# Top-k threshold search split between VectorE and ScalarE, with a two-stage bit search and a looser arena placement rule

A Trainium2 kernel in Tile, reviewed for correctness before it was run.

## The reference

~~~python
import math
import jax, jax.numpy as jnp
from jax import lax
import numpy as np
D_MODEL = 1024
BATCH = 1
SEQ = 1024
DEPTH = 1
CHUNK = 64
EPS = 1e-6
ATT_HEADS = 8
ATT_KV_HEADS = 2
ATT_HEAD_DIM = 64
IDX_HEADS = 8
IDX_HEAD_DIM = 64
TOPK_MAX = 256
Q_BLOCK = 128
MLSTM_HEADS = 4
MLSTM_QK_DIM = 64
MLSTM_V_DIM = 128
CONV_WIDTH = 4
MIX_A = ATT_HEADS * ATT_HEAD_DIM
MIX_B = MLSTM_HEADS * MLSTM_V_DIM
D_FF = 2816
SPLIT_WIDTHS = (
    ATT_HEADS * ATT_HEAD_DIM,
    ATT_KV_HEADS * ATT_HEAD_DIM,
    ATT_KV_HEADS * ATT_HEAD_DIM,
    IDX_HEADS * IDX_HEAD_DIM,
    IDX_HEAD_DIM,
    IDX_HEADS,
    MIX_B,
    MIX_B,
    MLSTM_HEADS,
    MLSTM_HEADS,
    MIX_B,
    D_MODEL,
    D_MODEL,
)
D_IN = sum(SPLIT_WIDTHS)
kernel_name = "hybrid_dsa_mlstm_macaron_block"
def rms_norm(x, g):
    xf = x.astype(jnp.float32)
    y = xf * lax.rsqrt(jnp.mean(xf * xf, axis=-1, keepdims=True) + EPS)
    return (y * g.astype(jnp.float32)).astype(x.dtype)
def swiglu_ffn(x, g, w_gate, w_up, w_down):
    h = rms_norm(x, g)
    return (jax.nn.silu(h @ w_gate) * (h @ w_up)) @ w_down
def split_columns(p):
    parts, off = [], 0
    for w in SPLIT_WIDTHS:
        parts.append(p[..., off:off + w])
        off += w
    return parts
def dsa_attention(q, k, v, iq, ik, iw):
    B, S = q.shape[0], q.shape[1]
    k_sel = min(TOPK_MAX, S // 4)
    nb = S // Q_BLOCK
    reps = ATT_HEADS // ATT_KV_HEADS
    idx_scale = (IDX_HEAD_DIM ** -0.5) * (IDX_HEADS ** -0.5)
    att_scale = ATT_HEAD_DIM ** -0.5
    key_pos = jnp.arange(S)
    qb = q.reshape(B, nb, Q_BLOCK, ATT_KV_HEADS, reps, ATT_HEAD_DIM).transpose(1, 0, 2, 3, 4, 5)
    iqb = iq.reshape(B, nb, Q_BLOCK, IDX_HEADS, IDX_HEAD_DIM).transpose(1, 0, 2, 3, 4)
    iwb = iw.reshape(B, nb, Q_BLOCK, IDX_HEADS).transpose(1, 0, 2, 3)
    ids = jnp.arange(nb, dtype=jnp.int32)
    def block(args):
        q_blk, iq_blk, iw_blk, bi = args
        t = bi * Q_BLOCK + jnp.arange(Q_BLOCK)
        logits = jnp.einsum('bqhd,bsd->bqhs', iq_blk, ik)
        score = jnp.einsum('bqhs,bqh->bqs', jax.nn.relu(logits), iw_blk).astype(jnp.float32) * idx_scale
        limit = (t // CHUNK + 1) * CHUNK
        allowed = key_pos[None, :] < limit[:, None]
        score = jnp.where(allowed[None], score, -jnp.inf)
        top_s, top_i = lax.top_k(score, k_sel)
        valid = jnp.isfinite(top_s)
        kg = jax.vmap(lambda kb, ib: kb[ib])(k, top_i)
        vg = jax.vmap(lambda vb, ib: vb[ib])(v, top_i)
        s = jnp.einsum('bqgrd,bqkgd->bqgrk', q_blk, kg).astype(jnp.float32) * att_scale
        s = jnp.where(valid[:, :, None, None, :], s, -jnp.inf)
        p = jax.nn.softmax(s, axis=-1).astype(vg.dtype)
        return jnp.einsum('bqgrk,bqkgd->bqgrd', p, vg)
    o = lax.map(block, (qb, iqb, iwb, ids))
    return o.transpose(1, 0, 2, 3, 4, 5).reshape(B, S, MIX_A)
def mlstm_branch(xm, vm, ig, fg, o_pre, conv_w, conv_b, w_mq, w_mk, b_i, b_f, head_g):
    B, S, _ = xm.shape
    H, L = MLSTM_HEADS, CHUNK
    nc = S // L
    xpad = jnp.pad(xm, ((0, 0), (CONV_WIDTH - 1, 0), (0, 0)))
    xc = conv_b + xpad[:, 0:S] * conv_w[0]
    for j in range(1, CONV_WIDTH):
        xc = xc + xpad[:, j:j + S] * conv_w[j]
    xc = jax.nn.silu(xc).reshape(B, S, H, MLSTM_V_DIM)
    q = jnp.einsum('bshc,hcd->bshd', xc, w_mq).astype(jnp.float32) * (MLSTM_QK_DIM ** -0.5)
    k = jnp.einsum('bshc,hcd->bshd', xc, w_mk).astype(jnp.float32)
    v = vm.reshape(B, S, H, MLSTM_V_DIM).astype(jnp.float32)
    log_i = (ig + b_i).astype(jnp.float32)
    log_f = jax.nn.log_sigmoid((fg + b_f).astype(jnp.float32))
    def to_chunks(a):
        a = a.reshape((B, nc, L) + a.shape[2:])
        perm = (1, 0, 3, 2) + tuple(range(4, a.ndim))
        return a.transpose(perm)
    tril = jnp.tril(jnp.ones((L, L), dtype=bool))
    def step(carry, inp):
        C, n, m = carry
        qc, kc, vc, ic, fc = inp
        b = jnp.cumsum(fc, axis=-1)
        D = b[..., :, None] - b[..., None, :] + ic[..., None, :]
        D = jnp.where(tril, D, -jnp.inf)
        inter = b + m[..., None]
        m_t = jnp.maximum(jnp.max(D, axis=-1), inter)
        W = jnp.einsum('bhtd,bhsd->bhts', qc, kc) * jnp.exp(D - m_t[..., None])
        w_int = jnp.exp(inter - m_t)
        num = jnp.einsum('bhts,bhsv->bhtv', W, vc) + w_int[..., None] * jnp.einsum('bhtd,bhdv->bhtv', qc, C)
        den = jnp.sum(W, axis=-1) + w_int * jnp.einsum('bhtd,bhd->bht', qc, n)
        h = num / jnp.maximum(jnp.abs(den), jnp.exp(-m_t))[..., None]
        bL = b[..., -1]
        wk = bL[..., None] - b + ic
        m_new = jnp.maximum(bL + m, jnp.max(wk, axis=-1))
        ws = jnp.exp(wk - m_new[..., None])
        wc = jnp.exp(bL + m - m_new)
        C_new = wc[..., None, None] * C + jnp.einsum('bhs,bhsd,bhsv->bhdv', ws, kc, vc)
        n_new = wc[..., None] * n + jnp.einsum('bhs,bhsd->bhd', ws, kc)
        return (C_new, n_new, m_new), h
    init = (jnp.zeros((B, H, MLSTM_QK_DIM, MLSTM_V_DIM), jnp.float32),
            jnp.zeros((B, H, MLSTM_QK_DIM), jnp.float32),
            jnp.zeros((B, H), jnp.float32))
    _, hs = lax.scan(step, init, (to_chunks(q), to_chunks(k), to_chunks(v), to_chunks(log_i), to_chunks(log_f)))
    h = hs.transpose(1, 0, 3, 2, 4).reshape(B, S, H, MLSTM_V_DIM)
    h = rms_norm(h, head_g.reshape(H, MLSTM_V_DIM)).reshape(B, S, MIX_B).astype(xm.dtype)
    return h * jax.nn.sigmoid(o_pre)
def setup_inputs(seed: int = 0) -> dict:
    key = jax.random.key(seed)
    ks = jax.random.split(key, 32)
    f32 = jnp.float32
    def nrm(k, shape, fan_in):
        return jax.random.normal(k, shape, f32) * (fan_in ** -0.5)
    def gain(k, shape):
        return 1.0 + 0.02 * jax.random.normal(k, shape, f32)
    Ld = DEPTH
    return {
        "x": jax.random.normal(ks[0], (BATCH, SEQ, D_MODEL), f32),
        "ffn1_norm": gain(ks[1], (Ld, D_MODEL)),
        "ffn1_w_gate": nrm(ks[2], (Ld, D_MODEL, D_FF), D_MODEL),
        "ffn1_w_up": nrm(ks[3], (Ld, D_MODEL, D_FF), D_MODEL),
        "ffn1_w_down": nrm(ks[4], (Ld, D_FF, D_MODEL), D_FF),
        "mix_norm": gain(ks[5], (Ld, D_MODEL)),
        "w_in": nrm(ks[6], (Ld, D_MODEL, D_IN), D_MODEL),
        "q_norm": gain(ks[7], (Ld, ATT_HEAD_DIM)),
        "k_norm": gain(ks[8], (Ld, ATT_HEAD_DIM)),
        "idx_k_norm": gain(ks[9], (Ld, IDX_HEAD_DIM)),
        "conv_w": nrm(ks[10], (Ld, CONV_WIDTH, MIX_B), CONV_WIDTH),
        "conv_b": 0.02 * jax.random.normal(ks[11], (Ld, MIX_B), f32),
        "w_mq": nrm(ks[12], (Ld, MLSTM_HEADS, MLSTM_V_DIM, MLSTM_QK_DIM), MLSTM_V_DIM),
        "w_mk": nrm(ks[13], (Ld, MLSTM_HEADS, MLSTM_V_DIM, MLSTM_QK_DIM), MLSTM_V_DIM),
        "b_i": 0.1 * jax.random.normal(ks[14], (Ld, MLSTM_HEADS), f32),
        "b_f": 3.0 + 0.1 * jax.random.normal(ks[15], (Ld, MLSTM_HEADS), f32),
        "m_head_norm": gain(ks[16], (Ld, MIX_B)),
        "w_proj_a": nrm(ks[17], (Ld, MIX_A, D_MODEL), MIX_A),
        "w_proj_b": nrm(ks[18], (Ld, MIX_B, D_MODEL), MIX_B),
        "w_out": nrm(ks[19], (Ld, D_MODEL, D_MODEL), D_MODEL),
        "ffn2_norm": gain(ks[20], (Ld, D_MODEL)),
        "ffn2_w_gate": nrm(ks[21], (Ld, D_MODEL, D_FF), D_MODEL),
        "ffn2_w_up": nrm(ks[22], (Ld, D_MODEL, D_FF), D_MODEL),
        "ffn2_w_down": nrm(ks[23], (Ld, D_FF, D_MODEL), D_FF),
    }
def reference(x, ffn1_norm, ffn1_w_gate, ffn1_w_up, ffn1_w_down, mix_norm, w_in,
              q_norm, k_norm, idx_k_norm, conv_w, conv_b, w_mq, w_mk, b_i, b_f,
              m_head_norm, w_proj_a, w_proj_b, w_out, ffn2_norm, ffn2_w_gate,
              ffn2_w_up, ffn2_w_down):
    B, S, _ = x.shape
    for l in range(DEPTH):
        x = x + 0.5 * swiglu_ffn(x, ffn1_norm[l], ffn1_w_gate[l], ffn1_w_up[l], ffn1_w_down[l])
        h = rms_norm(x, mix_norm[l])
        (aq, ak, av, iq, ik, iw, mx, mv, mi, mf, mo, ga, gb) = split_columns(h @ w_in[l])
        q = rms_norm(aq.reshape(B, S, ATT_HEADS, ATT_HEAD_DIM), q_norm[l])
        k = rms_norm(ak.reshape(B, S, ATT_KV_HEADS, ATT_HEAD_DIM), k_norm[l])
        v = av.reshape(B, S, ATT_KV_HEADS, ATT_HEAD_DIM)
        iq = iq.reshape(B, S, IDX_HEADS, IDX_HEAD_DIM)
        ik = rms_norm(ik, idx_k_norm[l])
        ya = dsa_attention(q, k, v, iq, ik, iw)
        yb = mlstm_branch(mx, mv, mi, mf, mo, conv_w[l], conv_b[l], w_mq[l], w_mk[l],
                          b_i[l], b_f[l], m_head_norm[l])
        merged = jax.nn.sigmoid(ga) * (ya @ w_proj_a[l]) + jax.nn.sigmoid(gb) * (yb @ w_proj_b[l])
        x = x + merged @ w_out[l]
        x = x + 0.5 * swiglu_ffn(x, ffn2_norm[l], ffn2_w_gate[l], ffn2_w_up[l], ffn2_w_down[l])
    return x
_drawn_inputs = setup_inputs
def setup_inputs(seed=0):
    import zlib
    import numpy as np
    out = dict(_drawn_inputs(seed))
    spreads = {}
    factors = {'ffn1_norm': 4.987,
     'mix_norm': 3.802,
     'q_norm': 25.15,
     'k_norm': 27.347,
     'idx_k_norm': 25.042,
     'conv_b': 5.701,
     'b_i': 64.0,
     'b_f': 64.0,
     'm_head_norm': 49.567,
     'ffn2_norm': 23.388}
    for name, (base, spread) in spreads.items():
        noise = np.random.default_rng([zlib.crc32(name.encode()), seed]).standard_normal(out[name].shape)
        drawn = base * np.exp(spread * noise) if base else spread * noise
        out[name] = __import__('jax').numpy.asarray(drawn.astype(out[name].dtype))
    for name, factor in factors.items():
        out[name] = (out[name] * factor).astype(out[name].dtype)
    return out
~~~

## The kernel before

This version passed the check below.

Parts that the change does not touch are left out, as marked.

~~~python
from contextlib import nullcontext
from types import SimpleNamespace
import concourse.bass as bass
import concourse.tile as tile
from concourse import mybir
from concourse.masks import make_identity
F32 = mybir.dt.float32
F32R = mybir.dt.float32r
BF16 = mybir.dt.bfloat16
I32 = mybir.dt.int32
AF = mybir.ActivationFunctionType
ALU = mybir.AluOpType
AX = mybir.AxisListType
PSUM = bass.MemoryType.PSUM
DRAM = bass.MemoryType.DRAM
P = 128
S = 1024
D = 1024
FF = 2816
EPS = 1e-6
NEG = -1e30
LOW = -3e38
TOPK = 256
RATE = {"in": 1, "v": 1, "scan": 2, "out": 1, "b": 1, "q": 1}
LEAD = 2
PACE = 1.2
ROOM = 13000
FILL_SCORES, FILL_SCAN, FILL_ATTN = 2, (1, 2, 1, 2, 2, 2, 2, 2), 6
SCORES_FILL, FIRST_FILL, ATTN_FILL = (lambda b: 0.2 * b), 2, 0.55
AQ, AK, AV, IQ, IK, IW = 0, 512, 640, 768, 1280, 1344
MX, MV, MI, MO, GA, GB = 1352, 1864, 2376, 2384, 2896, 3920
PAGE = 1024
PAGES = {"raw": 4, "gate": 1, "plain": 8, "round": 6, "more": 2, "side": 6, "swap": 8, "h0": 8, "h1": 8}
UNIT = 64
class Buf:
    clock = 1
    def __init__(self, seg, off, n):
        self.seg, self.off, self.n = seg, off, n
        self.f = seg.t[:, off:off + n]
        self.r = self.f.bitcast(F32R)
    def part(self, off, n):
        return Buf(self.seg, self.off + off, n)
    def free(self):
        u = self.seg.used
        for j in range(self.off // UNIT, self.off // UNIT - (-self.n // UNIT)):
            assert u[j]
            u[j] = False
            self.seg.freed[j] = Buf.clock
        Buf.clock += 1
class Segment:
    def __init__(self, pool, tag, pages):
        self.t = pool.tile([P, pages * PAGE], F32, name=tag, tag=tag, bufs=1)
        self.used = [False] * (pages * PAGE // UNIT)
        self.freed = [Buf.clock] * len(self.used)
        self.tag = tag
    def find(self, n, keep):
        k = -(-n // UNIT)
        best = None
        for i in range(0, len(self.used) - k + 1, 8 if k >= 8 and not keep else 1):
            if not any(self.used[i:i + k]):
                age = 0 if keep else max(self.freed[i:i + k])
                if best is None or age < best[0]:
                    best = (age, i)
                    if not age:
                        break
        return best
    def alloc(self, n, keep=False, at=None):
        at = at or self.find(n, keep)
        if at is None:
            return None
        for j in range(at[1], at[1] - (-n // UNIT)):
            self.used[j] = True
        return Buf(self, at[1] * UNIT, n)
class Arena:
    def __init__(self, *segs):
        self.segs = list(segs)
    def alloc(self, n, keep=False, soft=False):
        best = None
        for seg in self.segs:
            at = seg.find(n, keep)
            if at and (best is None or at[0] < best[1][0]):
                best = (seg, at)
        if best:
            return best[0].alloc(n, keep, best[1])
        if soft:
            return None
        raise MemoryError(f"{n} columns; used {[sum(s.used) * UNIT for s in self.segs]}")
class Weights:
    def __init__(self, k, ahead_load, ahead_split):
        self.k, self.items = k, []
        self.al, self.asp = ahead_load, ahead_split
        self.raw, self.ready = {}, {}
        self.nl = self.ns = self.i = 0
    def add(self, n, load):
        self.items.append((n, load))
    def _load(self):
        n, load = self.items[self.nl]
        b = self.k.own["raw"].alloc(n, False)
        if b:
            load(b.f)
            self.raw[self.nl] = b
            self.nl += 1
        return b
    def _split(self):
        k, j = self.k, self.ns
        raw = self.raw[j]
        hi = k.rr.alloc(raw.n, soft=True)
        lo = hi and k.rr.alloc(raw.n, soft=True)
        if not lo:
            if hi:
                hi.free()
# ... lines 112 to 119 left out
    def prime(self, load=None, split=None):
        n = len(self.items)
        load, split = (a if b is None else b for a, b in ((self.al, load), (self.asp, split)))
        while self.nl < min(n, self.i + load) and self._load():
            pass
        while self.ns < min(self.nl, self.i + split) and self._split():
            pass
        assert self.ns >= min(self.i, n), "no room for the next weights"
# ... lines 128 to 132 left out
ORDER = (0, 1, 5, 4, 6, 2, 3)
SEQ = [(p, q) for p in (0, 1) for q in ORDER[:2]] + [(p, q) for p in (0, 1) for q in ORDER[2:]]
SEQ += [(p, q) for p in range(2, 11) for q in ORDER]
MAKE = {0: (0, 1), 1: (5,), 2: (4,), 4: (6,), 5: (2,), 6: (3,)}
DOWN_ORDER = (0, 4, 5, 6, 2, 3, 1)
class Pairs:
    LOOK = 6
# ... lines 140 to 160 left out
    def _prep(self):
        k, v = self.k, self.k.nc.vector
        p, q, m = self.jobs[self.np]
        ahead = p == 1 and q < 2
        if ahead and (q, m) not in self.early:
            return False
        need = {0: (0,), 1: (1,), 3: (1,), 2: (1,), 4: ()}.get(q, (0, 1))
        if not ahead and any((p, m, h) not in self.raw for h in need):
            return False
        hi = k.rr.alloc(512, soft=True)
        lo = hi and k.rr.alloc(512, soft=True)
        n = {5: 2, 6: 1}.get(q, 0)
        tmp = [k.ar.alloc(512, soft=True) for _ in range(n)]
        if not lo or not all(tmp):
            for b in [hi, lo] + tmp:
                if b:
                    b.free()
            return False
        part = lambda h, y: self.raw[p, m, h].f.rearrange("p (k c) -> p k c", k=4)[:, :, y * P:y * P + P]
        a11, a12, a21, a22 = (part(h, y) if h in need and not ahead else None for y in range(2) for h in range(2))
        sq = lambda b: b.f.rearrange("p (k c) -> p k c", k=4)
        done = []
        if ahead:
# ... lines 184 to 196 left out
        elif q == 2:
            s2 = self.sums.pop((p, m))[1]
            v.tensor_tensor(sq(s2), a12, sq(s2), ALU.subtract)
            src, done = sq(s2), [s2]
        else:
            src = {0: a11, 1: a12, 3: a22}[q]
            if q == 3:
# ... lines 204 to 211 left out
    def prime(self):
        while self.nl < len(self.loads) and self._load():
            pass
        while self.np < min(len(self.jobs), self.i + self.LOOK) and self._prep():
            pass
    def get(self):
# ... lines 218 to 222 left out
class Down:
    LOOK = 4
    HOMES = {"11": ("h0",), "12": ("h1",), "22": ("raw", "more"), "21": ("h0",)}
    def __init__(self, k, d_a, wd, x_dram):
# ... lines 227 to 229 left out
        for name, first, ahead in (("11", 0, 7), ("12", 11, 11), ("22", 22, 14), ("21", 55, 14)):
            loads += [(first + j - ahead, name, j) for j in range(11)]
        loads += [(1 + 2 * t if t < 4 else 6 + 2 * t, "x", t) for t in range(8)]
        self.loads = sorted(loads, key=lambda l: l[0])
        self.got, self.ready, self.ok = {}, {}, {"raw", "more"}
        self.nl = self.np = 0
        self.x = None
    def _load(self):
        k, dma = self.k, self.k.nc.sync.dma_start
        _, what, j = self.loads[self.nl]
        if what == "x":
            dma(self.x.f[:, j * 1024:j * 1024 + 1024], self.x_dram[j])
        else:
            homes = ("plain", "gate") if what == "a" else [h for h in self.HOMES[what] if h in self.ok]
            b = None
            for h in homes:
                b = b or k.own[h].alloc(512)
            if not b:
                return False
            self.got[what, j] = b
            if what == "a":
                dma(b.f, self.d_a[self.steps[j]])
            else:
                r, c = (2 * j + int(what[0]) - 1) * P, (int(what[1]) - 1) * 512
                dma(b.f, self.wd[r:r + P, c:c + 512])
        self.nl += 1
        return True
    def prime(self, i):
        while self.nl < len(self.loads) and self.loads[self.nl][0] <= i and self._load():
            pass
    def prep(self, upto):
        k, v = self.k, self.k.nc.vector
        while self.np <= min(upto, 76):
            i = self.np
            q, j = self.steps[i]
            if ("a", i) not in self.got:
                return
            if not (q or ("11", j) in self.got):
                return
            four = []
            for _ in range(4):
                b = k.rr.alloc(512, soft=True)
                if not b:
                    for b in four:
                        b.free()
                    return
                four.append(b)
            a = self.got.pop(("a", i))
            get = lambda n: self.got[n, j]
            done = [a]
            if q == 0:
# ... lines 281 to 294 left out
            elif q == 3:
                w = get("12")
                v.tensor_tensor(w.f, w.f, get("21").f, ALU.subtract)
                done.append(w)
            else:
                w = get("21")
                done.append(w)
# ... lines 302 to 308 left out
    def evict(self, q, banks):
        k, v = self.k, self.k.nc.vector
        xv = self.x.f.rearrange("p (t d) -> p t d", t=8)
        at = 0
        for ps in banks:
            n = ps.shape[1] // 512
            pv = ps.rearrange("p (t d) -> p t d", t=n)
            x = lambda th, dh: xv[:, th * 4 + at:th * 4 + at + n, dh * 512:dh * 512 + 512]
            add = lambda o, s: v.scalar_tensor_tensor(o, pv, s, o, ALU.mult, ALU.add)
            if q == 0:
                if not at:
                    self.u = k.own["h1"].alloc(2048)
                u = self.u.f.rearrange("p (t d) -> p t d", t=4)[:, at:at + n]
                k.nc.scalar.activation(u, pv, AF.Copy, scale=0.5)
                add(x(0, 0), 0.5)
# ... lines 324 to 326 left out
            elif q == 5:
                u = self.u.f.rearrange("p (t d) -> p t d", t=4)[:, at:at + n]
                add(u, 0.5)
                for th, dh in ((0, 1), (1, 1), (1, 0)):
                    k.nc.gpsimd.tensor_tensor(x(th, dh), x(th, dh), u, ALU.add)
            elif q == 6:
                add(x(1, 1), 0.5)
                add(x(1, 0), 0.5)
            else:
                add(x(*{2: (0, 1), 3: (1, 0), 1: (0, 0)}[q]), -0.5 if q == 3 else 0.5)
            at += n
# ... lines 338 to 360 left out
class Block:
# ... lines 362 to 379 left out
    def psA(self, i=None):
        if i is None:
            i = self.turn = 1 - self.turn
        return self.ps.tile([P, 512], F32, name="psA", tag=f"A{i}", bufs=1)
    def psB(self):
        return self.ps.tile([P, 512], F32, name="psB", tag="B", bufs=2)
    def psS(self):
        return self.ps.tile([P, 1024], F32, name="psS", tag="S", bufs=2)
# ... lines 388 to 403 left out
    def close(self, tag):
        for a in (self.ar, self.rr):
            if self.own[tag] in a.segs:
                a.segs.remove(self.own[tag])
    def take(self, tag, n, keep=True):
        b = self.own[tag].alloc(n, keep)
        assert b, tag
        return b
    def step(self, n=1):
        for _ in range(n):
            next(self.bg, None)
    def mm3(self, ps, lhs, rhs, start, stop, more=False):
# ... lines 416 to 418 left out
        mm(ps, lhs[1], rhs[0], start=False, stop=stop, skip_group_check=more)
    def rsqrt_mean(self, ss, n, width):
        self.nc.vector.tensor_scalar(ss, ss, 1.0 / n, EPS, ALU.mult, ALU.add)
        self.nc.gpsimd.tensor_tensor(ss, ss, self.mhalf[:, :width], ALU.pow)
    def constants(self):
        nc, a, sb = self.nc, self.a, self.sb
        self.ident = sb.tile([P, P], F32, name="ident")
        make_identity(nc, self.ident)
        self.mhalf = sb.tile([P, 64], F32, name="mhalf")
        nc.gpsimd.memset(self.mhalf, -0.5)
        self.zero = sb.tile([P, P], F32, name="zero")
        nc.gpsimd.memset(self.zero, 0.0)
        self.ones32 = sb.tile([32, P], F32, name="ones32")
        nc.gpsimd.memset(self.ones32, 1.0)
        self.headsel = sb.tile([P, 2], F32, name="headsel")
# ... lines 434 to 436 left out
        self.cmask = sb.tile([P, 256], F32, name="cmask")
# ... lines 438 to 440 left out
        self.bif = sb.tile([P, 8], F32, name="bif")
    def params(self, *srcs):
# ... lines 443 to 445 left out
        rows = sb.tile([48, P], F32, name="rows", tag="rows", bufs=1)[:n]
# ... lines 447 to 454 left out
        par = sb.tile([P, n], F32, name=f"par{i}")
        nc.vector.tensor_copy(par, ps[:, :n])
        return par
    def more_constants(self):
# ... lines 459 to 468 left out
        self.g_qk = sb.tile([P, 1], F32, name="gqk")
# ... lines 470 to 583 left out
    def operands(self, xs, gain, spill=None):
        nc, ar, v = self.nc, self.ar, self.nc.vector
        T = self.T = {q: [None] * 4 for q in range(7)}
# ... lines 587 to 590 left out
        def put2(q, i, src, tag):
            hi, lo = self.take(tag, 1024), self.take(tag, 1024)
            self.split(hi.r, lo.r, src)
            for j in range(2):
                T[q][2 * i + j] = hi.part(j * 512, 512), lo.part(j * 512, 512)
        xn = []
        for t in range(4):
# ... lines 598 to 604 left out
        for k in range(8):
# ... lines 606 to 612 left out
            if k == 3:
                yield 0
        for n in xn:
            n.free()
        yield 1
        for t in range(4, 8):
            self.norm(xs[t], xs[t])
        b11, b21 = b1[:2], b1[2:]
        t1, t2, b22 = [], [], []
        for i in range(2):
# ... lines 623 to 633 left out
            t2.append(n)
        yield 5
        for i in range(2):
            put2(4, i, t1[i].f, "h0")
            t1[i].free()
        yield 4
        for x in xs:
            x.free()
        self.segment("h1", None)
        for i in range(2):
            v.tensor_tensor(b11[i].f, t2[i].f, b11[i].f, ALU.subtract)
            put2(6, i, b11[i].f, "h1")
            b11[i].free()
        yield 6
        for i in range(2):
            put2(2, i, b22[i].f, "h1")
            b22[i].free()
        yield 2
        self.segment("side", None)
        for i in range(2):
# ... lines 654 to 657 left out
        self.rr.segs.append(self.own["side"])
        yield 3
    def gate_up(self, pairs, d_a, early, last, first):
        nc, ar, v = self.nc, self.ar, self.nc.vector
        mm = nc.tensor.matmul
        made = set()
        kept = self.dr.tile([3, P, 512], F32, name="d_kept")
        st = {}
        def half(t, m):
            return t[:, m * 512:m * 512 + 512]
        def out(q, p, b):
            nc.sync.dma_start(d_a[q, p], b.f)
        def corner(s, at, m, b, ps):
            c = ar.alloc(512)
            v.tensor_tensor(c.f, b.f, ps, ALU.add)
            if m == 0:
                nc.scalar.activation(c.f, c.f, AF.Silu)
                s.sg[at] = c
            else:
                v.tensor_tensor(s.sg[at].f, s.sg[at].f, c.f, ALU.mult)
                c.free()
        for n, (p, q) in enumerate(SEQ):
            for t in MAKE.get(n, ()):
                while t not in made:
                    made.add(next(early))
            if p not in st:
                s = st[p] = SimpleNamespace(one=[None] * 2, u2=[None] * 2, u4=[None] * 2, sg={})
            s = st[p]
            if p == 1 and q == 5:
                s.one, s.sg[0, 0] = [ar.alloc(512) for _ in range(2)], ar.alloc(512)
                for i, b in enumerate((*s.one, s.sg[0, 0])):
                    nc.sync.dma_start(b.f, kept[i])
            for m in range(2):
                w = pairs.get()
                if q == 0 and not m:
                    s.x1 = self.psS()
                if q == 5 and not m:
                    s.x2 = self.psS()
                if q == 6 and not m:
                    s.x3 = (self.psA(0), self.psA(1))
                if q == 2 and not m:
                    s.x6 = (self.psB(), self.psB())
                ps = half(s.x1, m) if q < 2 else half(s.x2, m) if q in (4, 5) else (s.x6 if q == 2 else s.x3)[m]
                for j in range(4):
                    lhs = [b.r[:, j * P:(j + 1) * P] for b in w]
                    self.mm3(ps, lhs, [b.r for b in self.T[q][j]], j == 0 and q in (0, 5, 6, 2), j == 3, q in (1, 4, 3))
                for b in w:
                    b.free()
                if q == 0:
                    s.one[m] = ar.alloc(512)
                    nc.scalar.activation(s.one[m].f, ps, AF.Copy)
                elif q == 1:
                    if m == 0:
                        s.sg[0, 0] = ar.alloc(512)
                        nc.scalar.activation(s.sg[0, 0].f, ps, AF.Silu)
                    else:
                        v.tensor_tensor(s.sg[0, 0].f, s.sg[0, 0].f, ps, ALU.mult)
                elif q == 5:
                    s.u2[m] = ar.alloc(512)
                    v.tensor_tensor(s.u2[m].f, s.one[m].f, ps, ALU.add)
                elif q == 4:
                    s.u4[m] = s.one[m]
                    v.tensor_tensor(s.u4[m].f, s.one[m].f, ps, ALU.add)
                elif q == 6:
                    corner(s, (1, 1), m, s.u4[m], ps)
                elif q == 2:
                    corner(s, (0, 1), m, s.u4[m], ps)
                    s.u4[m].free()
                else:
                    corner(s, (1, 0), m, s.u2[m], ps)
                    s.u2[m].free()
            if q == 1:
                out(0, p, s.sg[0, 0])
                if p == 1:
                    for i, b in enumerate((*s.one, s.sg[0, 0])):
                        nc.sync.dma_start(kept[i], b.f)
                        b.free()
            elif q == 6:
                out(3, p, s.sg[1, 1])
            elif q == 3:
                a11, a12, a21, a22 = s.sg[0, 0], s.sg[1, 0], s.sg[0, 1], s.sg[1, 1]
                out(1, p, a12)
                s1, s4 = ar.alloc(512), ar.alloc(512)
# ... lines 741 to 748 left out
                for b in (a11, a12, a21, a22, s1, s4):
                    b.free()
                if not p and first:
                    first()
                if p == 9:
# ... lines 754 to 759 left out
    def ffn(self, xs, gain, pairs, wd, x_dram, spill=None, first=None, done=None):
        nc, ar, v = self.nc, self.ar, self.nc.vector
        d_a = self.dr.tile([7, 11, P, 512], F32, name="d_a")
# ... lines 763 to 780 left out
        down.run(done)
        return [down.x.part(t * 1024, 1024) for t in range(8)]
    def indexer(self, hT):
        nc, ar = self.nc, self.ar
# ... lines 785 to 790 left out
        for b in w:
            b.free()
        self.nat = ar.alloc(8 * 80, keep=True)
        nat = self.nat.f.rearrange("p (t c) -> p t c", t=8)
        for th in range(2):
# ... lines 796 to 817 left out
            cs = slice(th * 512, th * 512 + 512)
            nc.scalar.activation(self.khi.r[:, cs], ps, AF.Copy, scale=self.g_ik)
            nc.vector.scalar_tensor_tensor(self.klo.r[:, cs], ps, self.g_ik, self.khi.f[:, cs],
                                           ALU.mult, ALU.subtract)
        kd.free()
        ss.free()
        self.iws = ar.alloc(64, keep=True)
        nc.vector.tensor_scalar(self.iws.f.rearrange("p (t h) -> p t h", t=8), nat[:, :, 64:72],
                                64 ** -0.5 * 8 ** -0.5, None, ALU.mult)
        self.iqT = self.heads_T(hT, None)
    def heads_T(self, hT, each):
        nc, ar = self.nc, self.ar
        out = []
        for j in range(4):
            w = self.w.get()
            ta, tb = self.take("swap", 1024), self.take("swap", 1024)
            for th in (1, 0):
                ps = self.psA()
                self.proj(w, hT, th, ps)
                cs = slice(th * 512, th * 512 + 512)
                nc.scalar.activation(ta.r[0:64, cs], ps[0:64], AF.Copy)
                nc.scalar.activation(tb.r[64:128, cs], ps[64:128], AF.Copy)
                nc.vector.tensor_tensor(ta.r[64:128, cs], ps[0:64], ta.f[0:64, cs], ALU.subtract)
                nc.vector.tensor_tensor(tb.r[0:64, cs], ps[64:128], tb.f[64:128, cs], ALU.subtract)
                if each:
                    each(j, th, ps)
            for b in w:
                b.free()
            out += [ta, tb]
            self.step(RATE["q"])
        return out
    def qk(self, ps, q, b, khi, klo):
        W = (b + 1) * P
        n = W if W <= 512 else W // 2
        qb = q.r[:, b * P:(b + 1) * P]
        for s in range(W // n):
            o = ps[:, s * 512:s * 512 + n]
            self.nc.tensor.matmul(o, qb, khi.r[:, s * n:s * n + n], start=True, stop=False)
            last = self.nc.tensor.matmul(o, qb, klo.r[:, s * n:s * n + n], start=False, stop=True).ins
        if W <= 512:
            return ps[:, :W], lambda ap: ap, last
        return (ps.rearrange("p (s c) -> p s c", s=2)[:, :, :n],
                lambda ap: ap.rearrange("p (s c) -> p s c", s=2), last)
    def scores(self, hT):
        nc, ar = self.nc, self.ar
        self.tk = ar.alloc(12 * 8, keep=True), ar.alloc(512, keep=True)
        self.sc = {b: ar.alloc((b + 1) * P, keep=True) for b in range(2, 8)}
        ring = [ar.alloc(S, keep=True) for _ in range(3)]
        fill = (None for _ in range(FILL_SCORES) for _ in self.gate_steps(hT))
        due = 0
        for b in range(2, 8):
            W = (b + 1) * P
            sc = self.sc[b]
            for h in range(8):
                ps = self.psS()
                src, view, self.last = self.qk(ps, self.iqT[h], b, self.khi, self.klo)
                due += SCORES_FILL(b)
                while due >= 1:
                    next(fill, None)
                    due -= 1
                r = ring[h % 3].f[:, :W]
                nc.scalar.activation(view(r), src, AF.Relu)
                iw = self.iws.f[:, b * 8 + h:b * 8 + h + 1]
                if h == 0:
                    nc.vector.tensor_scalar(sc.f, r, iw, None, ALU.mult)
                else:
                    nc.vector.scalar_tensor_tensor(sc.f, r, iw, sc.f, ALU.mult, ALU.add)
            nc.vector.memset(sc.f[0:64, W - 64:W], LOW)
        for _ in fill:
            pass
        self.last = None
        for t in self.iqT + ring + [self.khi, self.klo, self.iws]:
            t.free()
    def topk(self):
        nc, ar = self.nc, self.ar
        v = nc.vector
        nb = 6
        sm, junk = self.tk
        col = lambda i: sm.f[:, i * 8:i * 8 + nb]
        cnt, sg, kk, pref, keep, cand, ngt = (col(i) for i in range(7))
        prefi, candi, keepi = pref.bitcast(I32), cand.bitcast(I32), keep.bitcast(I32)
        jv = junk.f.bitcast(BF16)
        one = lambda c, j: c[:, j:j + 1]
        width = [(b + 1) * P for b in range(2, 8)]
        sc = [self.sc[b].f for b in range(2, 8)]
        def count(thr):
            for j in range(nb):
                s = 0.0 if thr is None else one(thr, j)
                v.tensor_scalar(jv[:, :width[j]], sc[j], s, None, ALU.is_ge, ALU.add, accum_out=one(cnt, j))
        count(None)
        v.tensor_scalar(keep, cnt, float(TOPK), None, ALU.is_ge)
        v.tensor_scalar(sg, keep, 2.0, -1.0, ALU.mult, ALU.add)
        for j in range(nb):
            other = float(width[j] - TOPK + 1)
            v.tensor_scalar(one(kk, j), one(keep, j), TOPK - other, other, ALU.mult, ALU.add)
            v.tensor_scalar(sc[j], sc[j], one(sg, j), None, ALU.mult)
        v.memset(pref, 0.0)
        yield
        for bit in range(30, -1, -1):
            v.tensor_scalar(candi, prefi, 1 << bit, None, ALU.bitwise_or)
            count(cand)
            v.tensor_tensor(keepi, cnt, kk, ALU.is_ge)
            v.copy_predicated(prefi, keepi, candi)
            yield
        v.tensor_tensor(pref, pref, sg, ALU.mult)
        for j in range(nb):
            W = width[j]
            thr = one(pref, j)
            eq, pre = ar.alloc(W), ar.alloc(W)
            v.tensor_scalar(sc[j], sc[j], one(sg, j), None, ALU.mult)
            v.tensor_scalar(jv[:, :W], sc[j], thr, None, ALU.is_gt, ALU.add, accum_out=one(ngt, j))
            v.tensor_scalar(one(ngt, j), one(ngt, j), -1.0, float(TOPK), ALU.mult, ALU.add)
            v.tensor_scalar(eq.f, sc[j], thr, None, ALU.is_equal)
            v.tensor_tensor_scan(pre.f, eq.f, eq.f, 0.0, ALU.add, ALU.max)
            v.scalar_tensor_tensor(eq.f, pre.f, one(ngt, j), eq.f, ALU.is_le, ALU.mult)
            v.scalar_tensor_tensor(sc[j], sc[j], thr, eq.f, ALU.is_gt, ALU.add)
            v.tensor_scalar(sc[j], sc[j], 1.0, -NEG, ALU.subtract, ALU.mult)
            eq.free()
            pre.free()
            yield
        sm.free()
        junk.free()
    def gates(self):
        nc, ar = self.nc, self.ar
        v, act = nc.vector, nc.scalar
        nat = self.nat.f.rearrange("p (t c) -> p t c", t=8)
        g = ar.alloc(16 * 32, keep=True)
        c = lambda i: g.f[:, i * 32:i * 32 + 32]
        c3 = lambda i: c(i).rearrange("p (t h) -> p t h", t=8)
        lf, li, u, w1, d, l1 = (c(i) for i in range(6))
        bc = lambda o: self.bif[:, None, o:o + 4].to_broadcast([P, 8, 4])
        v.tensor_tensor(c3(1), nat[:, :, 72:76], bc(0), ALU.add)
        v.tensor_tensor(c3(0), nat[:, :, 76:80], bc(4), ALU.add)
        self.nat.free()
        v.scalar_tensor_tensor(u, lf, -1.0, lf, ALU.mult, ALU.min)
        act.activation(u, u, AF.Exp)
        v.tensor_scalar(w1, u, 1.0, None, ALU.add)
        v.tensor_scalar(d, w1, 1.0, None, ALU.subtract)
        act.activation(l1, w1, AF.Ln)
        v.tensor_scalar(w1, d, 0.0, None, ALU.is_equal)
        v.tensor_tensor(d, d, w1, ALU.add)
        v.tensor_tensor(l1, l1, w1, ALU.add)
        v.reciprocal(d, d)
        v.tensor_tensor(l1, l1, u, ALU.mult)
        v.tensor_tensor(l1, l1, d, ALU.mult)
        v.tensor_scalar(lf, lf, 0.0, None, ALU.min)
        v.tensor_tensor(lf, lf, l1, ALU.subtract)
        rw = ar.alloc(5 * P, keep=True)
        r = lambda i: rw.f[0:32, i * P:(i + 1) * P]
        ps = self.psB()
        for i in range(2):
            nc.tensor.transpose(ps[0:32, i * P:(i + 1) * P], c(i), self.ident)
        v.tensor_copy(rw.f[0:32, 0:2 * P], ps[0:32, 0:2 * P])
        lfr, lir, br, gr, mr = (r(i) for i in range(5))
        v.tensor_tensor_scan(br, lfr, self.zero[0:32, :], 0.0, ALU.add, ALU.add)
        v.tensor_tensor(gr, lir, br, ALU.subtract)
        v.tensor_tensor_scan(mr, gr, gr, LOW, ALU.max, ALU.max)
        dg = ar.alloc(64)
        id32 = self.ident[0:32, 0:32]
        v.tensor_scalar(dg.f[0:32, 0:32], id32, br[:, 127:128], None, ALU.mult)
        v.tensor_scalar(dg.f[0:32, 32:64], id32, mr[:, 127:128], None, ALU.mult)
        ps = self.psB()
        nc.tensor.matmul(ps[:, 0:64], self.ones32, dg.f[0:32, 0:64], start=True, stop=True)
        bL, gm, mp, me = (c(i) for i in range(6, 10))
        v.tensor_copy(g.f[:, 6 * 32:8 * 32], ps[:, 0:64])
        per_head = lambda ap, h: ap.rearrange("p (t h) -> p t h", h=4)[:, :, h]
        v.memset(mp[:, 0:4], 0.0)
        for h in range(4):
            v.tensor_tensor_scan(per_head(me, h), per_head(gm, h), per_head(bL, h), 0.0, ALU.max, ALU.add)
        v.tensor_copy(mp[:, 4:32], me[:, 0:28])
        v.tensor_tensor(me, gm, mp, ALU.max)
        v.tensor_tensor(dg.f[0:32, 0:32], id32, mp[0:32, :], ALU.mult)
        v.tensor_reduce(dg.f[0:32, 32:33], dg.f[0:32, 0:32], AX.X, ALU.add)
        v.tensor_scalar(mr, mr, dg.f[0:32, 32:33], None, ALU.max)
        nc.sync.dma_start(self.d_m.rearrange("t (h s) -> (t h) s", h=4), mr)
        ps = self.psB()
# ... lines 994 to 1002 left out
        v.tensor_tensor(c(5), mp, me, ALU.subtract)
        act.activation(g.f[:, 64:192], g.f[:, 64:192], AF.Exp)
        wcp = c(13)[:, 0:16]
        for e in range(2):
# ... lines 1007 to 1011 left out
    def mlstm_in(self, hT):
# ... lines 1013 to 1017 left out
        for h in range(4):
            o = (0, 64) if h % 2 == 0 else (64, 0)
            nc.sync.dma_start(wqk.f[:, h * P + o[0]:h * P + o[0] + 64], a["w_mq"][0, h])
            nc.sync.dma_start(wqk.f[:, h * P + o[1]:h * P + o[1] + 64], a["w_mk"][0, h])
        for h in range(4):
# ... lines 1023 to 1044 left out
            xc.free()
            self.step(RATE["in"])
        wqk.free()
        self.v1 = []
        for h in range(4):
# ... lines 1050 to 1055 left out
            for b in w:
                b.free()
            vh = ar.alloc(8 * 129, keep=True)
            v3 = vh.f.rearrange("p (t c) -> p t c", t=8)
            nc.gpsimd.memset(v3[:, :, 128:129], 1.0)
# ... lines 1061 to 1067 left out
            vT.free()
            self.step(RATE["v"])
            self.v1.append(v3)
            self.v1b = getattr(self, "v1b", []) + [vh]
    def mlstm(self, hT):
        nc, ar = self.nc, self.ar
        v = nc.vector
        mm = nc.tensor.matmul
        nd = [ar.alloc(4 * 129, keep=True) for _ in range(8)]
        nd3 = [b.f.rearrange("p (h c) -> p h c", h=4) for b in nd]
        sm = [ar.alloc(64, keep=True) for _ in range(2)]
        sqs = [ar.alloc(P, keep=True) for _ in range(2)]
        C = ar.alloc(2 * 129, keep=True)
        Cp = [C.f[:, i * 129:i * 129 + 129] for i in range(2)]
        v.memset(C.f, 0.0)
        for t in range(8):
# ... lines 1084 to 1091 left out
            E = ar.alloc(512)
            nc.sync.dma_start(E.f, self.d_m[t:t + 1, :].partition_broadcast(P)[:, 0, :])
            for h in range(4):
                r = t * 4 + h
                nc.scalar.activation(E.f[:, h * P:(h + 1) * P], E.f[:, h * P:(h + 1) * P], AF.Exp,
                                     bias=self.gn[:, r:r + 1], scale=-1.0)
            nc.gpsimd.affine_select(out=E.f.rearrange("p (h t) -> p h t", h=4),
                                    in_=E.f.rearrange("p (h t) -> p h t", h=4),
                                    compare_op=ALU.is_ge, fill=0.0, base=0,
                                    pattern=[[0, 4], [1, P]], channel_multiplier=-1)
            kq = self.psB()
# ... lines 1103 to 1131 left out
            o = nd3[t]
            den, ss, sq = sm[t % 2].f[:, 0:4], sm[t % 2].f[:, 4:8], sqs[t % 2]
            v.scalar_tensor_tensor(den, o[:, :, 128], -1.0, o[:, :, 128], ALU.mult, ALU.max)
            v.tensor_tensor(den, den, self.floor[:, t * 4:t * 4 + 4], ALU.max)
            v.reciprocal(den, den)
            for h in range(4):
                nc.scalar.activation(sq.f, o[:, h, 0:128], AF.Square, scale=den[:, h:h + 1],
                                     accum_out=ss[:, h:h + 1])
            self.rsqrt_mean(ss, 128, 4)
            v.tensor_tensor(den, den, ss, ALU.mult)
            v.tensor_tensor(o[:, :, 0:128], o[:, :, 0:128], den[:, :, None].to_broadcast([P, 4, P]), ALU.mult)
            for _ in range(FILL_SCAN[t]):
                self.gate(hT)
            self.step(RATE["scan"])
        for b in self.qT + self.kT + self.v1b + [C]:
            b.free()
        self.segment("swap", None)
        for b in (*sm, *sqs, self.gt, self.rw):
            b.free()
        ybT = []
        for h in range(4):
# ... lines 1153 to 1169 left out
            ybT.append(halves)
            self.step(RATE["out"])
        for b in nd:
            b.free()
# ... lines 1174 to 1177 left out
    def gate_steps(self, hT, bank=None):
        nc = self.nc
        kind, c, ths = next(self.gate_next)
        dst = self.d_sa if kind == "a" else self.d_tb
        w = self.w.get()
        for th in ths:
            ps = self.psA(bank)
            for k in range(8):
                lhs = [b.r[:, k * P:(k + 1) * P] for b in w]
                with self.tc.issue_after(self.last) if self.last else nullcontext():
                    self.mm3(ps, lhs, [b.r for b in hT[k][th]], k == 0, k == 7)
                yield
            s = self.take("gate", 512, False)
            nc.scalar.activation(s.f, ps, AF.Copy)
# ... lines 1192 to 1195 left out
    def gated_b(self):
        nc = self.nc
        for c in range(8):
            w = self.w.get()
            for th in range(2):
                at = self.d_tb[c, :, th * 512:th * 512 + 512]
                s = self.ar.alloc(512)
                nc.sync.dma_start(s.f, at)
                nc.scalar.activation(s.f, s.f, AF.Sigmoid)
                ps = self.psA()
                self.proj(w, self.ybT, th, ps)
                nc.vector.tensor_tensor(s.f, s.f, ps, ALU.mult)
                nc.sync.dma_start(at, s.f)
                s.free()
            for b in w:
# ... lines 1211 to 1288 left out
    def attention(self, hT):
# ... lines 1290 to 1293 left out
        def probs(b, g, pr):
            W = (b + 1) * P
# ... lines 1296 to 1426 left out
    def run(self, x, out):
# ... lines 1428 to 1442 left out
        d_x = self.dr.tile([8, P, D], F32, name="d_x")
        d_x2 = self.dr.tile([8, P, D], F32, name="d_x2")
        self.d_sa = self.dr.tile([8, P, S], F32, name="d_sa")
        self.d_m = self.dr.tile([8, 4 * P], F32, name="d_m")
        self.d_tb = self.dr.tile([8, P, S], F32, name="d_tb")
# ... lines 1448 to 1514 left out
_INS = ['x', 'ffn1_norm', 'ffn1_w_gate', 'ffn1_w_up', 'ffn1_w_down', 'mix_norm', 'w_in',
# ... lines 1516 to 1518 left out
def body(tc, args, out, block=Block):
    with tc.tile_pool(name="sb", bufs=1) as sb, \
            tc.tile_pool(name="ps", bufs=1, space=PSUM) as ps, \
            tc.tile_pool(name="dr", bufs=1, space=DRAM) as dr:
# ... lines 1523 to 1525 left out
def kernel(**inputs):
# ... lines 1527 to 1531 left out
    for name in _INS:
        a = np.ascontiguousarray(inputs[name])
        arrays[f"in_{name}_dram"] = a
        args[name] = nc.dram_tensor(f"in_{name}_dram", a.shape, mybir.dt.from_np(a.dtype),
                                    kind="ExternalInput").ap()
    out = nc.dram_tensor("out_0_dram", (1, S, D), F32, kind="ExternalOutput").ap()
# ... lines 1538 to 1542 left out
~~~

## The change

The change moves the counting for the widest score block off VectorE. ScalarE counts it with a Sign activation, whose accumulator gives 2n − W. For that block, the upper fifteen search bits run on a packed bf16 copy of the top halves of the scores. The lower sixteen run on residues, that is, scores minus the prefix found so far, with tiny thresholds scaled up so that half an ulp stays representable. The arena search now falls back to unaligned positions so the extra scratch can be placed.

~~~diff
--- before.py
+++ after.py
@@ -55,15 +55,18 @@
         self.tag = tag
     def find(self, n, keep):
         k = -(-n // UNIT)
         best = None
-        for i in range(0, len(self.used) - k + 1, 8 if k >= 8 and not keep else 1):
-            if not any(self.used[i:i + k]):
-                age = 0 if keep else max(self.freed[i:i + k])
-                if best is None or age < best[0]:
-                    best = (age, i)
-                    if not age:
-                        break
+        for step in (8, 1) if k >= 8 and not keep else (1,):
+            for i in range(0, len(self.used) - k + 1, step):
+                if not any(self.used[i:i + k]):
+                    age = 0 if keep else max(self.freed[i:i + k])
+                    if best is None or age < best[0]:
+                        best = (age, i)
+                        if not age:
+                            break
+            if best:
+                break
         return best
     def alloc(self, n, keep=False, at=None):
         at = at or self.find(n, keep)
         if at is None:
@@ -859,9 +862,9 @@
         return (ps.rearrange("p (s c) -> p s c", s=2)[:, :, :n],
                 lambda ap: ap.rearrange("p (s c) -> p s c", s=2), last)
     def scores(self, hT):
         nc, ar = self.nc, self.ar
-        self.tk = ar.alloc(12 * 8, keep=True), ar.alloc(512, keep=True)
+        self.tk = ar.alloc(15 * 8, keep=True), ar.alloc(448, keep=True), ar.alloc(512, keep=True)
         self.sc = {b: ar.alloc((b + 1) * P, keep=True) for b in range(2, 8)}
         ring = [ar.alloc(S, keep=True) for _ in range(3)]
         fill = (None for _ in range(FILL_SCORES) for _ in self.gate_steps(hT))
         due = 0
@@ -889,44 +892,87 @@
         for t in self.iqT + ring + [self.khi, self.klo, self.iws]:
             t.free()
     def topk(self):
         nc, ar = self.nc, self.ar
-        v = nc.vector
-        nb = 6
-        sm, junk = self.tk
+        v, act = nc.vector, nc.scalar
+        nb, na = 6, 5
+        sm, junk, junk2 = self.tk
         col = lambda i: sm.f[:, i * 8:i * 8 + nb]
-        cnt, sg, kk, pref, keep, cand, ngt = (col(i) for i in range(7))
-        prefi, candi, keepi = pref.bitcast(I32), cand.bitcast(I32), keep.bitcast(I32)
-        jv = junk.f.bitcast(BF16)
+        cnt, sg, kk, pref, keep, cand, ngt, neg, up, half, mag = (col(i) for i in range(11))
+        i32 = lambda c: c.bitcast(I32)
+        jv, jv2 = junk.f.bitcast(BF16), junk2.f.bitcast(BF16)
         one = lambda c, j: c[:, j:j + 1]
+        V, A = (lambda c: c[:, :na]), (lambda c: c[:, na:])
         width = [(b + 1) * P for b in range(2, 8)]
         sc = [self.sc[b].f for b in range(2, 8)]
-        def count(thr):
-            for j in range(nb):
+        def count(thr, js=range(nb)):
+            for j in js:
                 s = 0.0 if thr is None else one(thr, j)
-                v.tensor_scalar(jv[:, :width[j]], sc[j], s, None, ALU.is_ge, ALU.add, accum_out=one(cnt, j))
+                out = jv if j < na else jv2
+                v.tensor_scalar(out[:, :width[j]], sc[j], s, None, ALU.is_ge, ALU.add, accum_out=one(cnt, j))
+        def signs(src):
+            for j in range(na, nb):
+                act.activation(jv2[:, :width[j]], src[j], AF.Sign, bias=one(neg, j), accum_out=one(cnt, j))
+        def settle(part):
+            v.tensor_tensor(i32(part(keep)), part(cnt), part(kk), ALU.is_ge)
+            v.copy_predicated(i32(part(pref)), i32(part(keep)), i32(part(cand)))
         count(None)
         v.tensor_scalar(keep, cnt, float(TOPK), None, ALU.is_ge)
         v.tensor_scalar(sg, keep, 2.0, -1.0, ALU.mult, ALU.add)
+        top = ar.alloc(512, keep=True)
+        at, tops = 0, {}
         for j in range(nb):
-            other = float(width[j] - TOPK + 1)
-            v.tensor_scalar(one(kk, j), one(keep, j), TOPK - other, other, ALU.mult, ALU.add)
+            W = width[j]
+            other = float(W - TOPK + 1)
+            m, a = (1, 0) if j < na else (2, W)
+            v.tensor_scalar(one(kk, j), one(keep, j), m * (TOPK - other), m * other - a, ALU.mult, ALU.add)
             v.tensor_scalar(sc[j], sc[j], one(sg, j), None, ALU.mult)
+            if j >= na:
+                tops[j] = top.f.bitcast(BF16)[:, at:at + W]
+                v.tensor_copy(tops[j], sc[j].bitcast(BF16).rearrange("p (c e) -> p c e", e=2)[:, :, 1])
+                at += W
         v.memset(pref, 0.0)
         yield
-        for bit in range(30, -1, -1):
-            v.tensor_scalar(candi, prefi, 1 << bit, None, ALU.bitwise_or)
-            count(cand)
-            v.tensor_tensor(keepi, cnt, kk, ALU.is_ge)
-            v.copy_predicated(prefi, keepi, candi)
+        for bit in range(30, 15, -1):
+            if bit < 30:
+                settle(A)
+            v.tensor_scalar(i32(cand), i32(pref), 1 << bit, None, ALU.bitwise_or)
+            v.tensor_scalar(i32(A(neg)), i32(A(pref)), (1 << bit) - (1 << 15) - (1 << 31), None, ALU.bitwise_or)
+            signs(tops)
+            count(cand, range(na))
+            settle(V)
             yield
+        settle(A)
+        top.free()
+        v.tensor_scalar(mag, pref, 2.0 ** -60, 2.0 ** 64, ALU.is_lt, ALU.mult)
+        v.tensor_scalar(mag, mag, 1.0, None, ALU.max)
+        v.tensor_scalar(i32(up), i32(pref), 0x7F800000, None, ALU.bitwise_and)
+        v.scalar_tensor_tensor(up, up, 2.0 ** -126, mag, ALU.max, ALU.mult)
+        v.tensor_scalar(up, up, 2.0 ** -23, None, ALU.mult)
+        v.tensor_scalar(half, up, 0.5, None, ALU.mult)
+        v.tensor_tensor(pref, pref, mag, ALU.mult)
+        for j in range(nb):
+            v.tensor_scalar(sc[j], sc[j], one(mag, j), one(pref, j), ALU.mult, ALU.subtract)
+        v.memset(pref, 0.0)
+        yield
+        for bit in range(15, -1, -1):
+            if bit < 15:
+                settle(A)
+            v.scalar_tensor_tensor(cand, up, 2.0 ** bit, pref, ALU.mult, ALU.add)
+            v.scalar_tensor_tensor(A(neg), A(cand), -1.0, A(half), ALU.mult, ALU.add)
+            signs(sc)
+            count(cand, range(na))
+            settle(V)
+            yield
+        settle(A)
         v.tensor_tensor(pref, pref, sg, ALU.mult)
         for j in range(nb):
             W = width[j]
             thr = one(pref, j)
             eq, pre = ar.alloc(W), ar.alloc(W)
+            out = jv if j < na else jv2
             v.tensor_scalar(sc[j], sc[j], one(sg, j), None, ALU.mult)
-            v.tensor_scalar(jv[:, :W], sc[j], thr, None, ALU.is_gt, ALU.add, accum_out=one(ngt, j))
+            v.tensor_scalar(out[:, :W], sc[j], thr, None, ALU.is_gt, ALU.add, accum_out=one(ngt, j))
             v.tensor_scalar(one(ngt, j), one(ngt, j), -1.0, float(TOPK), ALU.mult, ALU.add)
             v.tensor_scalar(eq.f, sc[j], thr, None, ALU.is_equal)
             v.tensor_tensor_scan(pre.f, eq.f, eq.f, 0.0, ALU.add, ALU.max)
             v.scalar_tensor_tensor(eq.f, pre.f, one(ngt, j), eq.f, ALU.is_le, ALU.mult)
@@ -934,10 +980,10 @@
             v.tensor_scalar(sc[j], sc[j], 1.0, -NEG, ALU.subtract, ALU.mult)
             eq.free()
             pre.free()
             yield
-        sm.free()
-        junk.free()
+        for b in self.tk:
+            b.free()
     def gates(self):
         nc, ar = self.nc, self.ar
         v, act = nc.vector, nc.scalar
         nat = self.nat.f.rearrange("p (t c) -> p t c", t=8)
~~~

## The check

The check is the build for the chip, then a run in the instruction-level simulator with its race detector on. The run must end, and the outputs must be finite and agree with the reference within bounds. The ways it can end:

A. it passes
B. a data race: two accesses to the same memory (SBUF, PSUM or DRAM) that nothing orders, a PSUM bank conflict among them
C. a semaphore race: a wait that different increments can meet, or an increment or clear that is not ordered with a wait and can change what the wait sees
D. deadlock or hang: instructions wait on each other for ever, whether the build finds the cycle, the simulator stops, or the run times out
E. NaN or inf turns up in an output or on the way
F. wrong values: finite, but they differ from the reference by more than the check allows
G. a read of memory that was never written or still holds another tile's data, or an access out of bounds
H. the build refuses the kernel: no space, an operand or instruction that the hardware rules do not allow, or a check of the builder such as low-precision accumulation
I. the chip stops the program with an error

## The review, before the run

**Sign counting.** For j = 5, W = 1024, so `m, a = (2, W)` turns n ≥ K into 2n − W ≥ 2K − W. That is −512 for K = 256 and 514 for K = 769. The identity needs no sign to be zero.

In the first loop the bias is `pref | ((1<<bit) - (1<<15) - (1<<31))`. This is the negative of the candidate pattern less 0x8000. The bf16 tops are multiples of 0x10000, so none can equal it. The immediates fit int32 and need at most 16 significant bits.

In the second loop the bias is `-cand + half`, while residues in the open interval are whole multiples of `up`. Again none is zero. Sums of ±1 up to 1024 are exact in fp32.

**Order of settle.** `settle(A)` runs before `cand` is rewritten in the next trip, and once more after each loop. `settle(V)` runs in the same trip. V covers columns 0–4 and A column 5, so each accumulator result is consumed once. Tile orders the ACT write of `one(cnt, 5)` against its VectorE read, and likewise `neg` and `jv2`. No race found.

**Shapes and initialisation.**
- Eleven columns of stride 8 use 88 of the 120 columns in `sm`.
- `junk` is 448 fp32, or 896 bf16, which is width[4].
- `junk2` and `top` hold 1024 bf16, which is width[5].
- V(neg) is never written and never read.
- Index 1 of each bf16 pair is the high half.

**Residue numerics.** `pref` has zero low 16 bits, so its interval stays in one binade and the subtraction is exact there. Outside it, rounding is monotone and cannot cross a candidate. Equality with the threshold survives, as does the return through `sg`.

**Scaling for small thresholds.** `mag` becomes 2^64 where `pref < 2^-60`. Then this line runs over every column of the row:

`v.tensor_scalar(sc[j], sc[j], one(mag, j), one(pref, j), ALU.mult, ALU.subtract)`

Those columns include the masked ones. `nc.vector.memset(sc.f[0:64, W - 64:W], LOW)` put −3e38 there for rows 0–63 of every block. −3e38 · 2^64 is about −5.5e57, beyond fp32; the Trainium skill's VectorE page says the compute is FP32 internal. The write is −inf. No line clamps it or excludes those columns.

The trigger is a threshold of exactly zero. A score is zero when all eight ReLU logits are zero, roughly one key in 256. A row hits it when rank 256 falls inside that tie group. The positive fraction is spread broadly over queries, with a density near 1.2 at the needed rank. That gives about 1.2/256 per row. Six blocks of 64 masked rows are 384 rows, so about 1.8 such rows are expected and at least one is about 80% likely.

The −inf would still sort correctly. Sign gives −1, comparisons are false, and the mask ends at 0 or −1e30. The outputs would stay right, so the failure depends on whether non-finite intermediates are refused. The old search kept every score finite.

**Space.** Scratch grows by 448 columns, plus 512 for `top` until the first loop ends. The unaligned fallback changes placement and lets soft allocations succeed earlier, which could fragment a segment needed by a hard allocation. The omitted lines prevent a full count.

**Background steps.** The generator now has 39 yields instead of 38. The visible rates give about 40 steps (4 + 4 + 16 + 4 + 8 + 4), so it still fits.

**Hang.** No new tile slots or semaphores are introduced, so a cycle looks unlikely.

The place that deserves least trust is the multiplication by `mag` over columns holding LOW.

A 0.38, B 0.02, C 0.01, D 0.02, E 0.43, F 0.05, G 0.02, H 0.06, I 0.01

Forecast: E

## The result

The version produced NaN or inf.

~~~text
NonfiniteError: plain_63 has 128 nonfinite elements, 0.1953125%
~~~

## The repair

A later version passed the same check. Against the failing version:

~~~diff
--- before.py
+++ after.py
@@ -857,19 +857,19 @@
             o = ps[:, s * 512:s * 512 + n]
             self.nc.tensor.matmul(o, qb, khi.r[:, s * n:s * n + n], start=True, stop=False)
             last = self.nc.tensor.matmul(o, qb, klo.r[:, s * n:s * n + n], start=False, stop=True).ins
         if W <= 512:
             return ps[:, :W], lambda ap: ap, last
         return (ps.rearrange("p (s c) -> p s c", s=2)[:, :, :n],
                 lambda ap: ap.rearrange("p (s c) -> p s c", s=2), last)
     def scores(self, hT):
         nc, ar = self.nc, self.ar
-        self.tk = ar.alloc(15 * 8, keep=True), ar.alloc(448, keep=True), ar.alloc(512, keep=True)
+        self.tk = ar.alloc(16 * 8, keep=True), ar.alloc(448, keep=True), ar.alloc(512, keep=True)
         self.sc = {b: ar.alloc((b + 1) * P, keep=True) for b in range(2, 8)}
         ring = [ar.alloc(S, keep=True) for _ in range(3)]
         fill = (None for _ in range(FILL_SCORES) for _ in self.gate_steps(hT))
         due = 0
         for b in range(2, 8):
             W = (b + 1) * P
             sc = self.sc[b]
             for h in range(8):
                 ps = self.psS()
@@ -891,19 +891,19 @@
         self.last = None
         for t in self.iqT + ring + [self.khi, self.klo, self.iws]:
             t.free()
     def topk(self):
         nc, ar = self.nc, self.ar
         v, act = nc.vector, nc.scalar
         nb, na = 6, 5
         sm, junk, junk2 = self.tk
         col = lambda i: sm.f[:, i * 8:i * 8 + nb]
-        cnt, sg, kk, pref, keep, cand, ngt, neg, up, half, mag = (col(i) for i in range(11))
+        cnt, sg, kk, pref, keep, cand, ngt, neg, up, half, mag, cap, low = (col(i) for i in range(13))
         i32 = lambda c: c.bitcast(I32)
         jv, jv2 = junk.f.bitcast(BF16), junk2.f.bitcast(BF16)
         one = lambda c, j: c[:, j:j + 1]
         V, A = (lambda c: c[:, :na]), (lambda c: c[:, na:])
         width = [(b + 1) * P for b in range(2, 8)]
         sc = [self.sc[b].f for b in range(2, 8)]
         def count(thr, js=range(nb)):
             for j in js:
                 s = 0.0 if thr is None else one(thr, j)
@@ -943,20 +943,24 @@
             yield
         settle(A)
         top.free()
         v.tensor_scalar(mag, pref, 2.0 ** -60, 2.0 ** 64, ALU.is_lt, ALU.mult)
         v.tensor_scalar(mag, mag, 1.0, None, ALU.max)
         v.tensor_scalar(i32(up), i32(pref), 0x7F800000, None, ALU.bitwise_and)
         v.scalar_tensor_tensor(up, up, 2.0 ** -126, mag, ALU.max, ALU.mult)
         v.tensor_scalar(up, up, 2.0 ** -23, None, ALU.mult)
         v.tensor_scalar(half, up, 0.5, None, ALU.mult)
+        v.tensor_scalar(cap, pref, 2.0 ** -60, 3e38, ALU.is_ge, ALU.mult)
+        v.tensor_scalar(cap, cap, 1e18, None, ALU.max)
+        v.tensor_scalar(low, cap, -1.0, None, ALU.mult)
         v.tensor_tensor(pref, pref, mag, ALU.mult)
         for j in range(nb):
+            v.tensor_scalar(sc[j], sc[j], one(cap, j), one(low, j), ALU.min, ALU.max)
             v.tensor_scalar(sc[j], sc[j], one(mag, j), one(pref, j), ALU.mult, ALU.subtract)
         v.memset(pref, 0.0)
         yield
         for bit in range(15, -1, -1):
             if bit < 15:
                 settle(A)
             v.scalar_tensor_tensor(cand, up, 2.0 ** bit, pref, ALU.mult, ALU.add)
             v.scalar_tensor_tensor(A(neg), A(cand), -1.0, A(half), ALU.mult, ALU.add)
             signs(sc)
~~~

## Which parts matter

Each of these was run through the same check:

- only the part of the repair at lines 866 to 866 (from `self.tk = ar.alloc(15 * 8, keep=True), ar.alloc(448, keep=True), ar.al`) of the failing version: produced NaN or inf, as before
- only the part of the repair at lines 900 to 900 (from `cnt, sg, kk, pref, keep, cand, ngt, neg, up, half, mag = (col(i) for i`) of the failing version: produced NaN or inf, as before
- the repair without its part at lines 866 to 866 (from `self.tk = ar.alloc(15 * 8, keep=True), ar.alloc(448, keep=True), ar.al`) of the failing version: passed the check
- the repair without its part at lines 952 to 954 (from `v.tensor_tensor(pref, pref, mag, ALU.mult)`) of the failing version: produced NaN or inf, as before

## Why

**The fault.** Three lines combine. `scores` masks the last 64 columns of rows 0–63 in every block with `nc.vector.memset(sc.f[0:64, W - 64:W], LOW)`, where `LOW = -3e38`.

The new search then sets a per-row scale with `v.tensor_scalar(mag, pref, 2.0 ** -60, 2.0 ** 64, ALU.is_lt, ALU.mult)`. The next line raises it to at least 1. A row whose fifteen-bit prefix is below 2^-60 therefore gets 2^64.

Last, `v.tensor_scalar(sc[j], sc[j], one(mag, j), one(pref, j), ALU.mult, ALU.subtract)` applies that scale to every column, masked ones included. 3e38 · 1.84e19 is about 5.5e57. The fp32 limit is about 3.4e38, so the masked entries become infinite: −inf where `sg` is 1.

**Which rows.** The likely trigger is a threshold of exactly zero. A row keeps `sg` = 1 when at least 256 scores are ≥ 0. If fewer than 256 are above zero, the 256th largest is 0 and `pref` stays 0 through bits 30 to 16. Exact zeros arise when all eight ReLU values of a key are zero.

**How the message fits.** 128 elements at 0.1953125% means a view of 65536, which is 128 × 512. The whole `plain` segment would be 128 × 8192, so the count covers one accessed view. Among the widths 384, 512, 640, 768, 896 and 1024, only 512 fits: j = 1, the block b = 3. Then 128 is two rows of 64 masked columns. This also agrees with the loop order, since j = 0 comes earlier in program order and would be expected to be reported first if it had such a row.

This is inference. The message names no instruction, and the lines shown do not say which score buffer lies in `plain`.

**The repair.** The working part is `cap`, `low` and the clip `v.tensor_scalar(sc[j], sc[j], one(cap, j), one(low, j), ALU.min, ALU.max)` placed before the scaling. Where `pref` is below 2^-60, `cap` is 1e18, so LOW becomes −1e18, and −1e18 · 2^64 is about −1.8e37, which is finite. Elsewhere `cap` is 3e38 and the clip changes nothing, because LOW is exactly −3e38.

Order is kept as long as real scores stay far below 1e18. Masked keys still lie on the same side of every threshold as before. The clip removes the overflow where it arises, so it is a cure and not a silenced check.

The runs decide the parts:
- The repair without its part at lines 952 to 954, which holds the `cap`, `low` and clip lines, still produced NaN or inf.
- Line 900 alone changed nothing. It only names the two columns that the clip uses.
- Line 866 alone changed nothing, and the repair without it passed. Thirteen columns of stride 8 need 104, and `15 * 8` already gives 120. It has nothing to do with the fault.

The looser `Segment.find`, the Sign counting and the order of `settle` are unchanged by the repair, and the version containing them passed.

**Not settled.** The two affected rows and their `pref` values were not printed. Whether the failing version's outputs would have agreed with the reference is not run.

## On a chip

Probably only the checker objects: by the code, −inf still fails `is_ge`, `is_gt` and `is_equal`, and the final mask comes out finite. For the widest block this also needs Sign to return −1 for −inf. The Trainium skill's page on ScalarE's activation LUTs says infinities are answered by per-function constants but does not give Sign's, and no chip run is shown.

## The review in hindsight

The forecast was right, and the deciding step was following the masked columns into the rescaling line: "−3e38 · 2^64 is about −5.5e57, beyond fp32". The trigger it named, a threshold of zero inside a tie group, agrees with a count of 128 as two rows of 64.

Two points were weaker. It wrote that "the failure depends on whether non-finite intermediates are refused" and left A at 0.38. The list of endings already answered this, since E covers NaN or inf "in an output or on the way". The run agrees: the error names `plain_63`, an on-chip buffer.

The estimate of 1.8 rows over six blocks rested on "a density near 1.2", which it did not derive, and on eight logits having independent signs. If the report is read as block b = 3, two rows lay in that block alone, so the estimate may be low. It served to show that the trigger was likely, and that was enough.

## What to carry to other kernels

When a change multiplies a whole buffer by a data-dependent scale, multiply the largest sentinel in that buffer by the largest scale and compare with 3.4e38. A mask value such as −3e38 stays finite under comparison and a sign flip but has almost no headroom for scaling. Look for the rows that select the extreme scale, with exact zeros after ReLU first. Clamping before the multiplication cured this one.
